# A change to a kernel

A Trainium2 kernel in Tile. Each change is traced through the code before it is run; then its result is given, and at the end why.

## The inputs

From the reference program:

~~~python
D_MODEL = 1024
BATCH = 1
SEQ = 2048
DEPTH = 1
HEAD_DIM = 64
HEADS_PER_GROUP = 8
ATTN_GROUPS = ((128, 1), (512, 4), (2048, 16))
N_GROUPS = len(ATTN_GROUPS)
N_ATTN_HEADS = N_GROUPS * HEADS_PER_GROUP
ATTN_WIDTH = HEADS_PER_GROUP * HEAD_DIM
QKV_WIDTH = N_GROUPS * 3 * ATTN_WIDTH
BLOCK = 128
POOL_WINDOWS = (2, 4, 8, 16)
POOL_GROUPS = len(POOL_WINDOWS)
POOL_WIDTH = D_MODEL // 2
PGW = POOL_WIDTH // POOL_GROUPS
NUM_BUCKETS = 32
MAX_DISTANCE = 2048
EPS = 1e-6
SPLIT_SIZES = (QKV_WIDTH, ATTN_WIDTH, POOL_WIDTH, POOL_WIDTH, D_MODEL, D_MODEL)
SPLIT_POINTS = (QKV_WIDTH,
                QKV_WIDTH + ATTN_WIDTH,
                QKV_WIDTH + ATTN_WIDTH + POOL_WIDTH,
                QKV_WIDTH + ATTN_WIDTH + 2 * POOL_WIDTH,
                QKV_WIDTH + ATTN_WIDTH + 2 * POOL_WIDTH + D_MODEL)
IN_WIDTH = QKV_WIDTH + ATTN_WIDTH + 2 * POOL_WIDTH + 2 * D_MODEL
kernel_name = "hybrid_dilated_attn_pool_gated_block"
def setup_inputs(seed: int = 0) -> dict:
    key = jax.random.key(seed)
    ks = jax.random.split(key, 14)
    f32 = jnp.float32
    nrm = lambda k, shape, s: (jax.random.normal(k, shape, f32) * s).astype(f32)
    return {
        "x": nrm(ks[0], (BATCH, SEQ, D_MODEL), 1.0),
        "c": nrm(ks[1], (BATCH, D_MODEL), 1.0),
        "norm_g": 1.0 + nrm(ks[2], (DEPTH, D_MODEL), 0.05),
        "w_ada": nrm(ks[3], (DEPTH, D_MODEL, 3 * D_MODEL), 0.5 * D_MODEL ** -0.5),
        "b_ada": nrm(ks[4], (DEPTH, 3 * D_MODEL), 0.01),
        "w_in": nrm(ks[5], (DEPTH, D_MODEL, IN_WIDTH), D_MODEL ** -0.5),
        "pool_w": nrm(ks[6], (DEPTH, POOL_GROUPS, PGW, PGW), PGW ** -0.5),
        "pool_scale": 1.0 + nrm(ks[7], (DEPTH, POOL_WIDTH), 0.1),
        "w_attn_br": nrm(ks[8], (DEPTH, ATTN_WIDTH, D_MODEL), ATTN_WIDTH ** -0.5),
        "w_pool_br": nrm(ks[9], (DEPTH, POOL_WIDTH, D_MODEL), POOL_WIDTH ** -0.5),
        "w_out": nrm(ks[10], (DEPTH, D_MODEL, D_MODEL), D_MODEL ** -0.5),
        "rel_bias": nrm(ks[11], (NUM_BUCKETS, N_ATTN_HEADS), 0.5),
        "final_g": 1.0 + nrm(ks[12], (D_MODEL,), 0.05),
    }
def setup_inputs(seed=0):
    import zlib
    import numpy as np
    out = dict(_drawn_inputs(seed))
    spreads = {}
    factors = {'norm_g': 3.259, 'b_ada': 8.0}
    for name, (base, spread) in spreads.items():
        noise = np.random.default_rng([zlib.crc32(name.encode()), seed]).standard_normal(out[name].shape)
        drawn = base * np.exp(spread * noise) if base else spread * noise
        out[name] = __import__('jax').numpy.asarray(drawn.astype(out[name].dtype))
    for name, factor in factors.items():
        out[name] = (out[name] * factor).astype(out[name].dtype)
    return out
~~~

## The kernel

This version passes the check below.

~~~python
from contextlib import ExitStack
from itertools import chain, islice
import numpy as np
import concourse.bass as bass
import concourse.tile as tile
from concourse import mybir
from concourse.masks import make_identity
from concourse._compat import with_exitstack
F32 = mybir.dt.float32
F32R = mybir.dt.float32r
AF = mybir.ActivationFunctionType
ALU = mybir.AluOpType
AX = mybir.AxisListType
PSUM = bass.MemoryType.PSUM
DRAM = bass.MemoryType.DRAM
P = 128
S = 2048
D = 1024
HALF = 1024
KC = D // P
NH = 8
EPS = 1e-6
NEG = -1e30
OFF_Z, OFF_U, OFF_ZP, OFF_GA, OFF_GP = 4608, 5120, 5632, 6144, 7168
WINS = (2, 4, 8, 16)
STEP = (1, 4, 8)
NHIST = (1, 4, 8)
GORDER = (1, 2, 0)
PAD = 16
FW = 383
RW = 132
NBIG = 34
def buckets():
    n = np.arange(S + 1)
    nf = np.maximum(n, 1).astype(np.float32)
    large = 16 + (np.log(nf / np.float32(16)) / np.float32(np.log(S / 16)) * np.float32(16)).astype(np.int32)
    return np.where(n < 16, n, np.minimum(large, 31))
def bucket_table():
    bucket = buckets()
    tab = np.zeros((33, 3, FW), np.float32)
    for g in range(3):
        for s in range(FW):
            e = 255 - s
            if 0 <= e <= (128, 128, 256)[g] and (g < 2 or e % 2 == 0):
                tab[bucket[e * STEP[g]], g, s] = 1.0
            else:
                tab[32, g, s] = NEG
    return tab
def prev_masks():
    k, q = np.arange(P)[:, None], np.arange(P)[None]
    return np.concatenate([k > q, (k + q) % 2 == 1], axis=1).astype(np.float32)
def stream():
    seq = []
    for hp in range(4):
        for g in GORDER:
            b = g * 1536 + hp * P
            seq += [("in", b + 512, "col"), ("in", b, "col"), ("in", b + 1024, "col")]
    seq += [("in", OFF_U + c * P, "col") for c in range(4)]
    seq += [("in", OFF_ZP + c * P, "col") for c in range(4)]
    for off, br in ((OFF_GP, "pbr"), (OFF_GA, "abr")):
        if br == "abr":
            seq += [("in", OFF_Z + c * P, "col") for c in range(4)]
        for u in range(4):
            seq += [("in", off + u * 256, "col"), (br, u * 256, "wide0"), ("in", off + u * 256 + P, "col")]
    seq += [("out", n * 256, k) for n in range(4) for k in ("wide0", "wide1")]
    return seq
def pack_weights(w):
    res = []
    for src, c0, kind in stream():
        a = w[src].reshape(-1, P, w[src].shape[1])
        if kind == "col":
            a = a[:, :, c0:c0 + P]
        else:
            k0 = 4 * int(kind[-1])
            a = a[k0:k0 + 4, :, c0:c0 + 256]
        res.append(a.transpose(1, 0, 2).reshape(P, 1024))
    return np.stack(res)
def tview(ap, g, t):
    if g == 0:
        return ap[:, t * P:(t + 1) * P]
    if g == 1:
        n, r = divmod(t, 4)
        return ap[:, 512 * n + r:512 * (n + 1):4]
    return ap[:, t::8]
def by_tile(ap, g):
    return ap if g == 0 else ap.rearrange("p (i r) -> p r i", r=STEP[g])
def kslot(g, t):
    if g == 1:
        n, r = divmod(t, 4)
        return r * 256 + n * P
    return t * P
def run(*gens):
    for g in gens:
        for _ in g:
            pass
def weave(main, n_main, side, n_side, skip=0):
    done = 0
    for i, _ in enumerate(main):
        while i >= skip and done < (i + 1 - skip) * n_side // (n_main - skip):
            done += 1
            next(side, None)
def mixed(main, side):
    for _ in main:
        next(side, None)
        yield
@with_exitstack
def block_kernel(ctx: ExitStack, tc: tile.TileContext, x, cols, b_gate, w_ada, wpk, pool_w, rel_bias, final_g, onehot,
                 cntw, prevs, out):
    nc = tc.nc
    const = ctx.enter_context(tc.tile_pool(name="const", bufs=1))
    big = ctx.enter_context(tc.tile_pool(name="big", bufs=NBIG))
    wp = ctx.enter_context(tc.tile_pool(name="wp", bufs=1))
    att = ctx.enter_context(tc.tile_pool(name="att", bufs=2))
    sm = ctx.enter_context(tc.tile_pool(name="sm", bufs=4))
    dram = ctx.enter_context(tc.tile_pool(name="dram", bufs=1, space=DRAM))
    ps_mm = ctx.enter_context(tc.tile_pool(name="ps_mm", bufs=2, space=PSUM))
    ps_qk = ctx.enter_context(tc.tile_pool(name="ps_qk", bufs=2, space=PSUM))
    ps_t = ctx.enter_context(tc.tile_pool(name="ps_t", bufs=1, space=PSUM))
    ps_o = ctx.enter_context(tc.tile_pool(name="ps_o", bufs=1, space=PSUM))
    et = mybir.EngineType
    start = ExitStack()
    start.enter_context(tc.manual_schedule(engines={et.PE, et.SP, et.DVE, et.Activation, et.Pool}))
    cnt = [0]
    pending_stores = []
    freed = []
    def store(dst, src, wait=4):
        pending_stores.append([wait, dst, src])
    def tick(n=1):
        for p in pending_stores:
            p[0] -= n
        freed[:] = [i - 1 for i in freed]
        while freed and freed[0] <= 0:
            freed.pop(0)
            fetch_part()
        while pending_stores and pending_stores[0][0] <= 0:
            _, dst, src = pending_stores.pop(0)
            nc.sync.dma_start(out=dst, in_=src)
    def b4(dtype=F32, name="b", n=HALF):
        cnt[0] += 1
        return big.tile([P, n], dtype, name=f"{name}{cnt[0]}", tag="b")
    def mm():
        return ps_mm.tile([P, HALF], F32, name="mm", tag="mm")
    def tp():
        return ps_t.tile([P, 512], F32, name="tp", tag="tp")
    seq = stream()
    n_blocks = len(seq)
    first_out = n_blocks - 8
    order = (list(range(n_blocks)) + list(range(first_out, n_blocks))) * 2
    raws, parts, state = {}, {}, {"raw": 0, "part": 0, "used": 0}
    def fetch_raw():
        i = state["raw"]
        if i < len(order):
            t = wp.tile([P, HALF], F32, name="wraw", tag="wraw", bufs=2)
            nc.sync.dma_start(out=t, in_=wpk[order[i]])
            raws[i] = t
            state["raw"] += 1
    def fetch_part(copy=nc.vector.tensor_copy):
        i = state["part"]
        if i >= 2 * len(order):
            return
        b, q = divmod(i, 2)
        raw = raws[b][:, q * 512:(q + 1) * 512]
        hi = wp.tile([P, 512], F32R, name="whi", tag="whi", bufs=6)
        lo = wp.tile([P, 512], F32R, name="wlo", tag="wlo", bufs=6)
        copy(out=hi, in_=raw)
        nc.gpsimd.tensor_tensor(out=lo, in0=raw, in1=hi.bitcast(F32), op=ALU.subtract)
        parts[i] = (hi, lo)
        state["part"] += 1
        if q == 1:
            del raws[b]
            fetch_raw()
    def take(kind):
        b = state["used"]
        state["used"] += 1
        assert seq[order[b]][2] == kind, (seq[order[b]], kind)
        n = P if kind == "col" else 256
        res = []
        for q in range(2):
            hi, lo = parts.pop(2 * b + q)
            res += [(hi[:, i:i + n], lo[:, i:i + n]) for i in range(0, 512, n)]
        return res
    def free():
        freed.append(2)
    def split(dst_hi, dst_lo, src, eng=nc.gpsimd):
        nc.scalar.copy(out=dst_hi, in_=src)
        eng.tensor_tensor(out=dst_lo, in0=src, in1=dst_hi.bitcast(F32), op=ALU.subtract)
    def mm3(ps, wparts, mparts, csl=slice(0, P), frees=True):
        nk = len(wparts)
        for k in range(nk):
            whi, wlo = wparts[k][0][:, csl], wparts[k][1][:, csl]
            mhi, mlo = mparts[k]
            for j, (w, m) in enumerate(((whi, mhi), (whi, mlo), (wlo, mhi))):
                for n in range(2):
                    nc.tensor.matmul(ps[:, n * 512:(n + 1) * 512], lhsT=w, rhs=m[:, n * 512:(n + 1) * 512],
                                     start=(k == 0 and j == 0), stop=(k == nk - 1 and j == 2))
            if frees and k in (nk // 2 - 1, nk - 1):
                free()
            tick()
            yield
    ident = const.tile([P, P], F32, name="ident")
    make_identity(nc, ident)
    ones = const.tile([P, P], F32, name="ones")
    nc.vector.memset(ones, 1.0)
    col = const.tile([P, 36], F32, name="col")
    nc.sync.dma_start(out=col, in_=cols)
    c_col, ng_col, bsh_col, bsc_col, psc_col = (col[:, a:b] for a, b in ((0, 8), (8, 16), (16, 24), (24, 32), (32, 36)))
    cw = const.tile([P, 4, 16], F32, name="cw")
    prevm = const.tile([P, 2, P], mybir.dt.bfloat16, name="prevm")
    mhalf = const.tile([P, 1], F32, name="mhalf")
    nc.vector.memset(mhalf, -0.5)
    def load_x(h, p, dst):
        nc.sync.dma_start(out=dst, in_=x[h * HALF + p * P:h * HALF + (p + 1) * P, :])
    def rstd(ssq, eng=nc.vector):
        ms = sm.tile([P, 1], F32, name="ms")
        eng.tensor_scalar(out=ms, in0=ssq, scalar1=1.0 / D, scalar2=EPS, op0=ALU.mult, op1=ALU.add)
        r = sm.tile([P, 1], F32, name="r")
        nc.gpsimd.tensor_tensor(out=r, in0=ms, in1=mhalf, op=ALU.pow)
        return r
    def new_x(h, p):
        xt = b4(name="x")
        load_x(h, p, xt)
        return xt
    def x_norm(xt):
        junk = att.tile([P, D], mybir.dt.bfloat16, name="junk", tag="l", bufs=3)
        ssq = sm.tile([P, 1], F32, name="ssq")
        nc.scalar.activation(out=junk, in_=xt, func=AF.Square, accum_out=ssq)
        r = rstd(ssq, nc.gpsimd)
        nc.vector.tensor_scalar(out=xt, in0=xt, scalar1=r, scalar2=None, op0=ALU.mult)
        return xt
    btab = dram.tile([3, NH, P, 256], F32, name="btab")
    fd = dram.tile([3, NH, FW], F32, name="fd")
    rb = const.tile([33, 24], F32, name="rb")
    nc.vector.memset(rb, 1.0)
    nc.sync.dma_start(out=rb[0:32, :], in_=rel_bias)
    oh = b4(name="oh")
    oh2 = b4(name="oh")
    nc.sync.dma_start(out=oh[0:33, :2 * FW], in_=onehot[:, :2 * FW])
    nc.sync.dma_start(out=oh2[0:33, :FW], in_=onehot[:, 2 * FW:])
    def offset_rows():
        for g in range(3):
            src = oh2[0:33, :FW] if g == 2 else oh[0:33, g * FW:(g + 1) * FW]
            ps = bank(g)
            nc.tensor.matmul(ps[0:NH, :FW], lhsT=rb[:, g * NH:(g + 1) * NH], rhs=src, start=True, stop=True)
            f = b4(name="fs")[:NH, :FW]
            nc.scalar.copy(out=f, in_=ps[0:NH, :FW])
            nc.sync.dma_start(out=fd[g], in_=f)
    def bias_tables():
        for g in GORDER:
            src = bass.AP(tensor=fd.tensor, offset=fd.offset + g * NH * FW + 127, ap=[[FW, NH], [-1, P], [1, 256]])
            nc.sync.dma_start(out=btab[g], in_=src)
    wav = w_ada.rearrange("(k p) n -> p k n", p=P)
    def bank(i):
        if i % 4 < 2:
            return ps_qk.tile([P, 512], F32, name="hp", tag="qk")
        return tp() if i % 4 == 2 else ps_o.tile([P, 512], F32, name="ops", tag="ops")
    def transposed_x(tiles, p0, hp_):
        n = len(tiles) * P
        for k in range(KC):
            ps = bank(k)
            for j, xt in enumerate(tiles):
                nc.tensor.transpose(ps[:, j * P:(j + 1) * P], xt[:, k * P:(k + 1) * P], ident)
            if len(hp_) == k:
                hp_.append((b4(F32R, "hhi"), b4(F32R, "hlo")))
            hi, lo = (t[:, p0 * P:p0 * P + n] for t in hp_[k])
            t = att.tile([P, 512], F32, name="hraw", tag="l", bufs=3)[:, :n]
            nc.scalar.activation(out=t, in_=ps[:, :n], func=AF.Identity, scale=gmul[:, k:k + 1],
                                 bias=shift_c[:, k:k + 1])
            nc.vector.tensor_copy(out=hi, in_=t)
            (nc.gpsimd if k % 2 else nc.vector).tensor_tensor(out=lo, in0=t, in1=hi.bitcast(F32), op=ALU.subtract)
            yield
    xT = [b4(name="xT") for _ in range(KC)]
    def raw_x(q, k):
        ps = bank(k)
        for j in range(4):
            nc.tensor.transpose(ps[:, j * P:(j + 1) * P], xs[4 * q + j][:, k * P:(k + 1) * P], ident)
        nc.scalar.copy(out=xT[k][:, q * 512:(q + 1) * 512], in_=ps)
    shift_c = const.tile([P, KC], F32, name="shift_c")
    scale_c = const.tile([P, KC], F32, name="scale_c")
    gmul = const.tile([P, KC], F32, name="gmul")
    hparts = []
    xs = [new_x(0, p) for p in range(8)]
    def ada_load(b):
        ts = []
        for q in range(4):
            t = b4(name="wada")
            for j in range(2):
                nc.sync.dma_start(out=t.rearrange("p (k j n) -> p k j n", j=2, n=256)[:, :, j, :],
                                  in_=wav[:, 2 * q:2 * q + 2, j * D + b * 256:j * D + b * 256 + 256])
            ts.append(t)
        return ts
    def ada_add(acc, t, k):
        if k == 0:
            nc.vector.tensor_scalar(out=acc, in0=t, scalar1=c_col[:, 0:1], scalar2=None, op0=ALU.mult)
        else:
            nc.vector.scalar_tensor_tensor(out=acc, in0=t, scalar=c_col[:, k:k + 1], in1=acc, op0=ALU.mult, op1=ALU.add)
    def ada_sum(ts, acc, ks):
        for k in ks:
            ada_add(acc, ts[k // 2][:, (k % 2) * 512:(k % 2) * 512 + 512], k)
    def ada_columns(b, acc):
        ps = bank(2 + b % 2)
        for i in range(4):
            nc.tensor.matmul(ps[:, i:i + 1], lhsT=acc[:, i * P:(i + 1) * P], rhs=ones[:, 0:1], start=(i == 0),
                             stop=(i == 3))
        bs = slice(2 * b, 2 * b + 2)
        nc.vector.tensor_tensor(out=scale_c[:, bs], in0=ps[:, 2:4], in1=bsc_col[:, bs], op=ALU.add)
        nc.vector.scalar_tensor_tensor(out=gmul[:, bs], in0=scale_c[:, bs], scalar=1.0, in1=ng_col[:, bs], op0=ALU.add,
                                       op1=ALU.mult)
        nc.vector.tensor_tensor(out=shift_c[:, bs], in0=ps[:, 0:2], in1=bsh_col[:, bs], op=ALU.add)
    def h_chunk(k, eng):
        t = xT[k]
        nc.scalar.activation(out=t, in_=t, func=AF.Identity, scale=gmul[:, k:k + 1], bias=shift_c[:, k:k + 1])
        hi, lo = b4(F32R, "hhi"), b4(F32R, "hlo")
        nc.scalar.copy(out=hi, in_=t)
        eng.tensor_tensor(out=lo, in0=t, in1=hi.bitcast(F32), op=ALU.subtract)
        hparts.append((hi, lo))
    def tile_constants():
        pm = b4(name="pm", n=2 * P)
        nc.sync.dma_start(out=pm, in_=prevs)
        nc.gpsimd.tensor_copy(out=prevm.rearrange("k m q -> k (m q)"), in_=pm)
    def next_h(hp_, tiles):
        for p in range(0, 8, 2):
            for i, _ in enumerate(transposed_x(tiles[p:p + 2], p, hp_)):
                if p and p < 6 and i in (3, 4):
                    x_norm(tiles[p + i - 1])
                yield
            if p < 4:
                tiles += [new_x(1, p + 4), new_x(1, p + 5)]
    kh = [[dram.tile([NHIST[g], P, 2, P], F32, name=f"kh{g}_{q}") for q in range(4)] for g in range(3)]
    vh = [[dram.tile([NHIST[g], P, P], F32, name=f"vh{g}_{q}") for q in range(4)] for g in range(3)]
    attn_d = [dram.tile([P, 4, HALF], F32, name=f"attn_d{h}") for h in range(2)]
    rows = [[dram.tile([HALF, 2, RW], F32, name=f"rows{h}_{q}") for q in range(4)] for h in range(2)]
    ucar = const.tile([P, 4, PAD], F32, name="ucar")
    gate_d = dram.tile([P, D], F32, name="gate_d")
    def first_unit(res):
        g = GORDER[0]
        blocks = [ada_load(0)]
        fetch_raw()
        fetch_raw()
        for b in range(1, 4):
            blocks.append(ada_load(b))
        accs = [b4(name="ada")[:, :512] for _ in range(4)]
        for p in range(6):
            x_norm(xs[p])
        for k in range(2):
            raw_x(0, k)
        x_norm(xs[6])
        ada_sum(blocks[0], accs[0], range(2))
        for k in range(2, 4):
            raw_x(0, k)
        x_norm(xs[7])
        for k in range(4, 8):
            raw_x(0, k)
        offset_rows()
        ada_sum(blocks[0], accs[0], range(2, 8))
        for k in range(8):
            raw_x(1, k)
        ada_columns(0, accs[0])
        for _ in range(6):
            fetch_part()
        ada_sum(blocks[1], accs[1], range(2))
        wts = [take("col") for _ in range(3)]
        kp, qp = mm(), mm()
        vp = [ps_qk.tile([P, 512], F32, name="vp", tag="qk") for _ in range(2)]
        dsts = [[kp[:, :512], kp[:, 512:]], [qp[:, :512], qp[:, 512:]], vp]
        def products(k, bs):
            hhi, hlo = hparts[k]
            for b in bs:
                whi, wlo = wts[b][k]
                for j, (w, m) in enumerate(((whi, hhi), (whi, hlo), (wlo, hhi))):
                    for n in range(2):
                        nc.tensor.matmul(dsts[b][n], lhsT=w, rhs=m[:, n * 512:(n + 1) * 512],
                                         start=(k == 0 and j == 0), stop=(k == KC - 1 and j == 2))
        for b in range(4):
            h_chunk(2 * b, nc.gpsimd if 0 < b < 3 else nc.vector)
            if b < 3:
                ada_sum(blocks[b + 1], accs[b + 1], range(4 if b else 2, 8))
            if b < 2:
                ada_sum(blocks[b + 2], accs[b + 2], range(4))
            h_chunk(2 * b + 1, nc.gpsimd if b < 3 else nc.vector)
            if 0 < b < 3:
                ada_columns(b + 1, accs[b + 1])
            products(2 * b, range(2))
            if b == 0:
                ada_columns(b + 1, accs[b + 1])
            products(2 * b, range(2, 3))
            tick()
            products(2 * b + 1, range(3))
            if b % 2:
                for _ in range(3):
                    free()
            tick()
        tick()
        bias_tables()
        nc.sync.dma_start(out=cw, in_=cntw)
        put_k(0, g, 0, kp, res)
        put_q(g, qp, res)
        vT = res["vT"] = b4(name="vT")
        for n in range(2):
            nc.scalar.copy(out=vT.rearrange("p (r n i) -> p n r i", r=4, n=2)[:, n],
                           in_=vp[n].rearrange("p (i r) -> p r i", r=4))
        load_bias(g, 0, res)
    def by_slot(t, g):
        return t if g == 0 else t.rearrange("p (r i) -> p r i", r=STEP[g])
    def put_k(h, g, hp, ps, res):
        nh = NHIST[g]
        khi, klo = b4(F32R, "khi"), b4(F32R, "klo")
        nc.scalar.copy(out=by_slot(khi, g), in_=by_tile(ps, g))
        nc.vector.tensor_tensor(out=by_slot(klo, g), in0=by_tile(ps, g), in1=by_slot(khi, g).bitcast(F32),
                                op=ALU.subtract)
        if h == 0:
            for i, t in enumerate((khi, klo)):
                if g == 1:
                    src = t.rearrange("p (r n i) -> p r n i", r=4, n=2)[:, :, 1, :]
                else:
                    src = t[:, HALF - nh * P:].rearrange("p (t i) -> p t i", i=P)
                store(kh[g][hp][:, :, i, :].rearrange("t p i -> p t i"), src.bitcast(F32))
        res["k"] = khi, klo
    def put_q(g, ps, res):
        qhi, qlo = b4(F32R, "qhi"), b4(F32R, "qlo")
        nc.scalar.activation(out=by_slot(qhi, g), in_=by_tile(ps, g), func=AF.Copy, scale=0.125)
        nc.vector.scalar_tensor_tensor(out=by_slot(qlo, g), in0=by_tile(ps, g), scalar=0.125,
                                       in1=by_slot(qhi, g).bitcast(F32), op0=ALU.mult, op1=ALU.subtract)
        res["q"] = qhi, qlo
    def load_bias(g, hp, res):
        bt = res["bias"] = att.tile([P, 2, 256], F32, name="bias", tag="bias", bufs=2)
        nc.sync.dma_start(out=bt, in_=btab[g, 2 * hp:2 * hp + 2].rearrange("h q k -> q h k"))
    def unit(h, g, hp, hparts, res):
        ps = mm()
        yield from mm3(ps, take("col"), hparts)
        put_k(h, g, hp, ps, res)
        ps = mm()
        yield from mm3(ps, take("col"), hparts)
        put_q(g, ps, res)
        load_bias(g, hp, res)
        ps = mm()
        yield from mm3(ps, take("col"), hparts)
        vT = res["vT"] = b4(name="vT")
        nc.scalar.copy(out=by_slot(vT, g), in_=by_tile(ps, g))
    def attention(h, g, hp, res):
        ks, qs = res["k"], res["q"]
        v = b4(name="v")
        vcur = [v[:, t * P:(t + 1) * P] for t in range(8)]
        bt = res["bias"]
        edge = lambda t: g == 2 or (g == 1 and t < 4) or (g == 0 and t == 0)
        st = [{} for _ in range(8)]
        if g == 0:
            attnT = b4(name="attnT")
        def prefetch(t):
            if t >= 8:
                return
            d = st[t]
            d["prev"] = None
            if h == 1 and edge(t):
                ht = {0: 0, 1: t % 4, 2: t}[g]
                d["kh"] = att.tile([P, 2, 256], F32R, name="khist", tag="khist", bufs=3)
                nc.sync.dma_start(out=d["kh"][:, :, 0:P].bitcast(F32), in_=kh[g][hp][ht])
                k0 = kslot(g, t)
                for i in range(2):
                    nc.sync.dma_start(out=d["kh"][:, i, P:256].bitcast(F32), in_=ks[i][:, k0:k0 + P].bitcast(F32))
                d["prev"] = att.tile([P, P], F32, name="vhist", tag="vhist", bufs=4)
                nc.sync.dma_start(out=d["prev"], in_=vh[g][hp][ht])
            elif not edge(t):
                d["prev"] = vcur[t - (1, 4)[g]]
        def flip(q):
            ps = tp()
            for t in range(4 * q, 4 * q + 4):
                k0 = kslot(g, t)
                nc.tensor.transpose(ps[:, (t % 4) * P:(t % 4) * P + P], res["vT"][:, k0:k0 + P], ident)
            nc.scalar.copy(out=v[:, q * 512:(q + 1) * 512], in_=ps)
            for t in range(4 * q, 4 * q + 4) if h == 0 else ():
                i = t - 8 + NHIST[g]
                if i >= 0 and g < 2:
                    store(vh[g][hp][i], vcur[t])
                elif i >= 0:
                    for j in range(2):
                        store(vh[g][hp][i][1 - j::2], vcur[t][j::2])
        def logits(t):
            d = st[t]
            if g == 0:
                d["row3"] = sm.tile([P, 3, RW], F32, name="row3", tag="row3", bufs=5)
                nc.sync.dma_start(out=d["row3"][:, 0:2, :], in_=rows[h][hp][t * P:(t + 1) * P])
                d["rw"] = d["row3"][:, 2, :]
            else:
                d["rw"] = sm.tile([P, RW], F32, name="row", tag="row", bufs=5)
            nk = d["nk"] = P if h == 0 and edge(t) else 256
            l = d["l"] = att.tile([P, 2, 256], F32, name="l", tag="l", bufs=3)
            rw = d["rw"]
            k0 = kslot(g, t)
            if nk == P:
                keys = [k[:, k0:k0 + P] for k in ks]
            elif not edge(t):
                keys = [k[:, k0 - P:k0 + P] for k in ks]
            else:
                keys = [d["kh"][:, i, :] for i in range(2)]
            qt = [q[:, k0:k0 + P] for q in qs]
            qks = [ps_qk.tile([P, 512], F32, name="qk", tag="qk") for _ in range(2)]
            for j, (qi, ki) in enumerate(((0, 0), (1, 0), (0, 1))):
                for i in range(2):
                    a = slice(64 * i, 64 * i + 64)
                    nc.tensor.matmul(qks[i][:, :nk], lhsT=qt[qi][a], rhs=keys[ki][a], start=(j == 0), stop=(j == 2))
            nm = rw[:, 128:130]
            for i in range(2):
                nc.vector.tensor_tensor_reduce(out=l[:, i, :nk], in0=qks[i][:, :nk], in1=bt[:, i, 256 - nk:],
                                               scale=-1.0, scalar=1e38, op0=ALU.add, op1=ALU.min,
                                               accum_out=nm[:, i:i + 1])
            for i in range(2):
                nc.scalar.activation(out=l[:, i, :nk], in_=l[:, i, :nk], func=AF.Exp, scale=-1.0,
                                     bias=nm[:, i:i + 1], accum_out=rw[:, 130 + i:131 + i])
            if nk == 256:
                prev, cur = l[:, :, 0:P], l[:, :, P:256]
                if g < 2:
                    d["far"] = sm.tile([P, 2], F32, name="far")
                    junk = att.tile([P, P], mybir.dt.bfloat16, name="dot", tag="dot", bufs=1)
                    nc.vector.tensor_tensor(out=cur, in0=cur, in1=prev, op=ALU.add)
                    for i in range(2):
                        nc.vector.tensor_tensor_reduce(out=junk, in0=prev[:, i, :], in1=ident, scale=1.0, scalar=0.0,
                                                       op0=ALU.mult, op1=ALU.add, accum_out=d["far"][:, i:i + 1])
                else:
                    for i in range(2):
                        nc.vector.tensor_tensor(out=cur[:, :, i::2], in0=cur[:, :, i::2], in1=prev[:, :, 1 - i::2],
                                                op=ALU.add)
        def transposed(t):
            d = st[t]
            nk = d["nk"]
            pps = tp()[:, :256].rearrange("p (i q) -> p i q", i=2)
            for i in range(2):
                nc.tensor.transpose(pps[:, i, :], d["l"][:, i, nk - P:nk], ident)
            pT = d["pT"] = att.tile([P, 2, 2, P], F32, name="pT", tag="pT", bufs=2)
            nc.scalar.copy(out=pT[:, 1], in_=pps)
            if nk == 256:
                m = prevm[:, g // 2, :].unsqueeze(1).broadcast_to([P, 2, P])
                nc.gpsimd.tensor_tensor(out=pT[:, 0], in0=pT[:, 1], in1=m, op=ALU.mult)
                nc.gpsimd.tensor_tensor(out=pT[:, 1], in0=pT[:, 1], in1=pT[:, 0], op=ALU.subtract)
                if g < 2:
                    vd = d["vd"] = att.tile([P, P], F32, name="vd", tag="vd", bufs=2)
                    nc.gpsimd.tensor_tensor(out=vd, in0=d["prev"], in1=vcur[t], op=ALU.subtract)
        def output(t):
            d = st[t]
            ops = ps_o.tile([P, 512], F32, name="ops", tag="ops")
            full = d["nk"] == 256
            vs = [(1, vcur[t])] + ([(0, d["prev"])] if full else [])
            for i in range(2):
                hs = slice(i * 64, (i + 1) * 64)
                for b, vv in vs:
                    nc.tensor.matmul(ops[:, hs], lhsT=d["pT"][:, b, i, :], rhs=vv[:, hs], start=(b == 1),
                                     stop=(b == 0 or not full))
            rw = d["rw"]
            if full and g < 2:
                for i in range(2):
                    hs = slice(i * 64, (i + 1) * 64)
                    nc.vector.scalar_tensor_tensor(out=rw[:, hs], in0=d["vd"][:, hs], scalar=d["far"][:, i:i + 1],
                                                   in1=ops[:, hs], op0=ALU.mult, op1=ALU.add)
            else:
                nc.vector.tensor_copy(out=rw[:, 0:P], in_=ops[:, :P])
            if g:
                dst = rows[h][hp][:, g - 1, :]
                if g == 1:
                    n, r = divmod(t, 4)
                    dst = dst[512 * n + r:512 * (n + 1):4, :]
                else:
                    dst = dst[t::8, :]
                store(dst, rw, 2)
                return
            row = d["row3"]
            nm, den = row[:, :, 128:130], row[:, :, 130:132]
            mn = sm.tile([P, 1, 2], F32, name="mn")
            nc.vector.tensor_reduce(out=mn.rearrange("p o h -> p (o h)"), in_=nm.rearrange("p g h -> p h g"),
                                    axis=AX.X, op=ALU.min)
            e = sm.tile([P, 3, 2], F32, name="e")
            nc.vector.tensor_tensor(out=e, in0=mn.broadcast_to([P, 3, 2]), in1=nm, op=ALU.subtract)
            nc.scalar.activation(out=e, in_=e, func=AF.Exp)
            wd = sm.tile([P, 3, 2], F32, name="wd")
            nc.vector.tensor_tensor(out=wd, in0=e, in1=den, op=ALU.mult)
            sd = sm.tile([P, 1, 2], F32, name="sd")
            nc.vector.tensor_reduce(out=sd.rearrange("p o h -> p (o h)"), in_=wd.rearrange("p g h -> p h g"),
                                    axis=AX.X, op=ALU.add)
            nc.vector.reciprocal(out=sd, in_=sd)
            nc.vector.tensor_tensor(out=e, in0=e, in1=sd.broadcast_to([P, 3, 2]), op=ALU.mult)
            ov = row[:, :, 0:P].rearrange("p g (h c) -> p g h c", c=64)
            nc.vector.tensor_tensor(out=ov, in0=ov, in1=e.unsqueeze(3).broadcast_to([P, 3, 2, 64]), op=ALU.mult)
            nc.vector.tensor_tensor(out=row[:, 0, 0:P], in0=row[:, 0, 0:P], in1=row[:, 1, 0:P], op=ALU.add)
            nc.vector.tensor_tensor(out=row[:, 0, 0:P], in0=row[:, 0, 0:P], in1=row[:, 2, 0:P], op=ALU.add)
        def joined(t):
            aps = tp() if t < 7 else ps_o.tile([P, 512], F32, name="ops", tag="ops")
            nc.tensor.transpose(aps[:, :P], st[t]["row3"][:, 0, 0:P], ident)
            nc.scalar.copy(out=attnT[:, t * P:(t + 1) * P], in_=aps[:, :P])
        prefetch(0)
        prefetch(1)
        yield
        for s in range(12):
            if s < 8:
                prefetch(s + 2)
                logits(s)
                yield
            if s < 2:
                flip(s)
                yield
            if 1 <= s < 9:
                transposed(s - 1)
                yield
            if 2 <= s < 10:
                output(s - 2)
                yield
            if g == 0 and 4 <= s:
                joined(s - 4)
                yield
        if g == 0:
            store(attn_d[h][:, hp, :], attnT)
    def sigmoid(ps):
        s = b4(name="sg")
        nc.scalar.activation(out=s, in_=ps, func=AF.Sigmoid)
        return s
    def msplit(m, eng=nc.gpsimd):
        hi, lo = b4(F32R, "mhi"), b4(F32R, "mlo")
        nc.scalar.copy(out=hi, in_=m)
        eng.tensor_tensor(out=lo, in0=m, in1=hi.bitcast(F32), op=ALU.subtract)
        return [(hi[:, j * 512:(j + 1) * 512], lo[:, j * 512:(j + 1) * 512]) for j in range(2)]
    def branch(hparts, gated, merged, mparts=None):
        add = bool(merged)
        if not add:
            merged += [[], []]
        for u in range(4):
            if not add:
                for q in range(2):
                    merged[q].append(b4(name="mg"))
            for j in range(2):
                ps = mm()
                yield from mm3(ps, take("col"), hparts)
                sg = sigmoid(ps)
                if j == 0:
                    wb = take("wide0")
                elif u == 3 and add:
                    for i in range(3):
                        mparts += msplit(merged[0][i])
                ps = mm()
                yield from mm3(ps, wb, gated, slice(j * P, (j + 1) * P), frees=(j == 1))
                msl = slice(j * 512, j * 512 + 512)
                for q in range(2):
                    psl = slice(q * 512, q * 512 + 512)
                    if not add:
                        nc.vector.tensor_tensor(out=merged[q][u][:, msl], in0=ps[:, psl], in1=sg[:, psl], op=ALU.mult)
                    else:
                        nc.vector.tensor_tensor(out=sg[:, psl], in0=ps[:, psl], in1=sg[:, psl], op=ALU.mult)
                        m = merged[q][u][:, msl]
                        (nc.vector if u == 3 else nc.gpsimd).tensor_tensor(out=m, in0=m, in1=sg[:, psl], op=ALU.add)
        if add:
            mparts += msplit(merged[0][3])
    def pool_in(h, hparts, pooled, todo):
        for gi in range(4):
            ps = mm()
            for _ in mm3(ps, take("col"), hparts):
                next(todo[0], None) if todo else None
                yield
            cur = b4(name="u0")
            nc.scalar.copy(out=cur, in_=ps)
            todo[:] = [chain(*todo, pool_sums(h, gi, cur, pooled))]
    def pool_sums(h, gi, u0, pooled):
        pad = ucar[:, gi, :]
        if h == 0:
            pad = sm.tile([P, PAD], F32, name="pad", tag="pad")
            nc.vector.memset(pad, 0.0)
            nc.vector.tensor_copy(out=ucar[:, gi, :], in_=u0[:, HALF - PAD:])
        cur = u0
        d = 1
        while d < WINS[gi]:
            nxt = b4(name="us")
            nc.vector.tensor_tensor(out=nxt[:, d:], in0=cur[:, d:], in1=cur[:, :HALF - d], op=ALU.add)
            nc.vector.tensor_tensor(out=nxt[:, :d], in0=cur[:, :d], in1=pad[:, PAD - d:], op=ALU.add)
            if 2 * d < WINS[gi]:
                npad = sm.tile([P, PAD], F32, name="pad", tag="pad")
                nc.vector.tensor_tensor(out=npad[:, 2 * d - 1:], in0=pad[:, 2 * d - 1:], in1=pad[:, d - 1:PAD - d],
                                        op=ALU.add)
                pad = npad
            cur = nxt
            d *= 2
            yield
        if h == 0:
            nc.vector.tensor_tensor(out=cur[:, :PAD], in0=cur[:, :PAD], in1=cw[:, gi, :], op=ALU.mult)
        nc.vector.scalar_tensor_tensor(out=cur, in0=cur, scalar=1.0 / WINS[gi], in1=u0, op0=ALU.mult, op1=ALU.subtract)
        yield
        phi, plo = b4(F32R, "phi"), b4(F32R, "plo")
        split(phi, plo, cur)
        pooled.append((phi, plo))
        yield
    def pool_weights():
        pw = b4(name="pw", n=512)
        nc.sync.dma_start(out=pw.rearrange("c (g e) -> c g e", e=P), in_=pool_w.rearrange("g c e -> c g e"))
        pwh = b4(F32R, "pwh", 512)
        pwl = b4(F32R, "pwl", 512)
        split(pwh, pwl, pw)
        return pwh, pwl
    def pool_out(hparts, pooled, gated, pwh, pwl, todo):
        for gi in range(4):
            ps = mm()
            for _ in mm3(ps, take("col"), hparts):
                next(todo[0], None)
                yield
            assert len(pooled) > gi
            sg = sigmoid(ps)
            nc.vector.tensor_tensor(out=sg, in0=ps, in1=sg, op=ALU.mult)
            phi, plo = pooled[gi]
            gsl = slice(gi * P, (gi + 1) * P)
            for q in range(2):
                sl = slice(q * 512, (q + 1) * 512)
                ps = bank(q)
                for i, (w, m) in enumerate(((pwh, phi), (pwh, plo), (pwl, phi))):
                    nc.tensor.matmul(ps, lhsT=w[:, gsl], rhs=m[:, sl], start=(i == 0), stop=(i == 2))
                nc.vector.scalar_tensor_tensor(out=sg[:, sl], in0=ps, scalar=psc_col[:, gi:gi + 1], in1=sg[:, sl],
                                               op0=ALU.mult, op1=ALU.mult)
            ghi, glo = b4(F32R, "gphi"), b4(F32R, "gplo")
            split(ghi, glo, sg)
            gated.append((ghi, glo))
    def attn_gate(h, hparts, gated):
        for c in range(4):
            ps = mm()
            yield from mm3(ps, take("col"), hparts)
            sg = sigmoid(ps)
            nc.vector.tensor_tensor(out=sg, in0=ps, in1=sg, op=ALU.mult)
            at = b4(name="at")
            nc.sync.dma_start(out=at, in_=attn_d[h][:, c, :])
            nc.gpsimd.tensor_tensor(out=at, in0=at, in1=sg, op=ALU.mult)
            ghi, glo = b4(F32R, "gahi"), b4(F32R, "galo")
            split(ghi, glo, at)
            gated.append((ghi, glo))
    def gate_rows():
        bg = b4(name="bg")
        nc.sync.dma_start(out=bg, in_=b_gate.partition_broadcast(P))
        acc = b4(name="ada")
        ts = []
        for k in range(KC + 2):
            if k < KC:
                ts.append(b4(name="wada"))
                nc.sync.dma_start(out=ts[k], in_=wav[:, k, 2 * D:])
            if k >= 2:
                ada_add(acc, ts[k - 2], k - 2)
            yield
        for _ in range(4):
            yield
        for n in range(2):
            sl = slice(n * 512, (n + 1) * 512)
            ps = tp()
            nc.tensor.matmul(ps, lhsT=ones, rhs=acc[:, sl], start=True, stop=True)
            nc.vector.tensor_tensor(out=bg[:, sl], in0=ps, in1=bg[:, sl], op=ALU.add)
            yield
        nc.sync.dma_start(out=gate_d, in_=bg)
    def out_half(h, q, mparts, rows_bc):
        gate_bc, fg_bc = rows_bc
        lag = 2 - h * q
        ys, ssqs = [], []
        for p in range(4):
            y = b4(name="y")
            load_x(h, 4 * q + p, y)
            ys.append(y)
            ssqs.append(sm.tile([P, 4], F32, name="ssq4"))
        def finish(n, p, t):
            y = ys[p][:, n * 256:(n + 1) * 256]
            (nc.gpsimd if n < 2 else nc.vector).tensor_tensor(out=y, in0=y, in1=t, op=ALU.add)
            nc.scalar.activation(out=t, in_=y, func=AF.Square, accum_out=ssqs[p][:, n:n + 1])
        def normed(p):
            y = ys[p]
            ssq = sm.tile([P, 1], F32, name="ssq")
            nc.vector.tensor_reduce(out=ssq, in_=ssqs[p], axis=AX.X, op=ALU.add)
            r = rstd(ssq, nc.gpsimd)
            yo = b4(name="yo")
            nc.vector.tensor_tensor(out=yo, in0=y, in1=fg_bc, op=ALU.mult)
            nc.scalar.activation(out=yo, in_=yo, func=AF.Copy, scale=r)
            t0 = h * HALF + (4 * q + p) * P
            store(out[t0:t0 + P, :], yo, 2)
        for n in range(4):
            wo = take("wide0") + take("wide1")
            pst = mm()
            def product(k, p, fresh, last, pos):
                mhi, mlo = (t[:, p * P:(p + 1) * P] for t in mparts[k])
                for i, (st, mv) in enumerate(((mhi, wo[k][0]), (mhi, wo[k][1]), (mlo, wo[k][0]))):
                    nc.tensor.matmul(pst[:, pos:pos + 256], lhsT=st, rhs=mv, start=(fresh and i == 0),
                                     stop=(last and i == 2))
            if n < 3:
                for k in range(KC):
                    for p in range(4):
                        product(k, p, k == 0 and p % 2 == 0, k == KC - 1 and p % 2 == 1, p * 256)
                    if k % 2:
                        free()
                    tick()
                    yield
                t = b4(name="yt").rearrange("p (t c) -> p t c", c=256)
                gn = gate_bc[:, n * 256:(n + 1) * 256].unsqueeze(1).broadcast_to([P, 4, 256])
                nc.vector.tensor_tensor(out=t, in0=pst.rearrange("p (t c) -> p t c", c=256), in1=gn, op=ALU.mult)
                for p in range(4):
                    finish(n, p, t[:, p, :])
            else:
                for p in range(4):
                    if p:
                        pst = mm()
                    for k in range(KC):
                        product(k, p, k == 0, k == KC - 1, 0)
                        if p == 3 and k % 2:
                            free()
                        if k % 4 == 3:
                            tick()
                            yield
                    t = att.tile([P, 256], F32, name="yt", tag="pT", bufs=2)
                    nc.vector.tensor_tensor(out=t, in0=pst[:, :256], in1=gate_bc[:, n * 256:],
                                            op=ALU.mult)
                    finish(n, p, t)
                    if p >= lag:
                        normed(p - lag)
                for p in range(4 - lag, 4):
                    normed(p)
    for h in range(2):
        queue, n_queue = iter(()), 0
        gates = gate_rows() if h == 0 else iter(())
        for hp in range(4):
            for g in GORDER:
                res = {}
                if not (h or hp) and g == GORDER[0]:
                    first_unit(res)
                    start.close()
                    ctx.enter_context(tc.manual_schedule(engines={et.PE, et.SP}))
                    tile_constants()
                else:
                    main = unit(h, g, hp, hparts, res)
                    weave(mixed(main, gates) if hp or g == GORDER[-1] else main, 24, queue, n_queue, 1)
                    run(queue)
                queue = attention(h, g, hp, res)
                n_queue = 28 if g else 36
        pooled, merged, gated = [], [], []
        pwh, pwl = pool_weights()
        todo = []
        weave(pool_in(h, hparts, pooled, todo), 32, queue, n_queue)
        run(queue)
        run(pool_out(hparts, pooled, gated, pwh, pwl, todo))
        run(branch(hparts, gated, merged))
        gated = []
        run(attn_gate(h, hparts, gated))
        m0 = []
        run(branch(hparts, gated, merged, m0))
        rows_bc = b4(name="gate"), b4(name="fg")
        nc.sync.dma_start(out=rows_bc[0], in_=gate_d)
        nc.sync.dma_start(out=rows_bc[1], in_=final_g.partition_broadcast(P))
        mparts = []
        xs1, hparts = [], [] if h == 0 else hparts
        def ahead():
            for i in range(4):
                if h == 0:
                    xs1.append(new_x(1, i))
                yield
            for i in range(4):
                mparts.extend(msplit(merged[1][i], nc.vector))
                yield
                if h == 0:
                    x_norm(xs1[i])
                yield
        side = ahead()
        weave(out_half(h, 0, m0, rows_bc), 32, side, 12, 2)
        run(side)
        if h == 0:
            side = next_h(hparts, xs1)
            weave(out_half(h, 1, mparts, rows_bc), 32, side, 32, 1)
            run(side)
        else:
            run(out_half(h, 1, mparts, rows_bc))
    tick(100)
_OUT_SHAPE = (S, D)
def kernel(**inputs):
    import concourse.bacc as _bacc
    import concourse.tile as _tile
    from concourse import mybir as _mybir
    from concourse.bass_utils import run_bass_kernel_spmd as _run
    v = {k: np.asarray(a) for k, a in inputs.items()}
    chunks = lambda a: a.reshape(-1, P).T
    b_ada = v["b_ada"][0]
    cols = np.concatenate([chunks(v["c"][0]), chunks(v["norm_g"][0]), chunks(b_ada[:D]), chunks(b_ada[D:2 * D]),
                           chunks(v["pool_scale"][0])], axis=1)
    cntw = np.stack([np.float32(w) / np.minimum(np.arange(1, PAD + 1), w).astype(np.float32) for w in WINS])
    wpk = pack_weights({"in": v["w_in"][0], "abr": v["w_attn_br"][0], "pbr": v["w_pool_br"][0], "out": v["w_out"][0]})
    arrs = {
        "x": v["x"][0], "cols": cols, "b_gate": b_ada[2 * D:], "w_ada": v["w_ada"][0], "wpk": wpk,
        "pool_w": v["pool_w"][0], "rel_bias": v["rel_bias"], "final_g": v["final_g"],
        "onehot": bucket_table().reshape(33, 3 * FW),
        "cntw": np.ascontiguousarray(np.broadcast_to(cntw, (P, 4, PAD))),
        "prevs": prev_masks(),
    }
    nc = _bacc.Bacc("TRN2", target_bir_lowering=False, num_devices=1)
    arrays, args = {}, []
    for name, a in arrs.items():
        a = np.ascontiguousarray(a)
        arrays[f"in_{name}_dram"] = a
        args.append(nc.dram_tensor(f"in_{name}_dram", a.shape, _mybir.dt.from_np(a.dtype), kind="ExternalInput").ap())
    args.append(nc.dram_tensor("out_0_dram", _OUT_SHAPE, F32, kind="ExternalOutput").ap())
    with _tile.TileContext(nc) as tc:
        block_kernel(tc, *args)
    r = _run(nc, [arrays], core_ids=[0])
    return r.results[0]["out_0_dram"].reshape(1, S, D)
~~~

## The check

Each version is built for the chip and then run in the instruction-level simulator with its race detector on. The run must end, and the outputs must be finite and agree with the reference within bounds. A version can fail by a data race, a semaphore race, a deadlock, NaN or inf, wrong values, a read of memory that it has not written, or a refusal by the build. The simulator fills memory that was never written with NaN and refuses most reads of bytes that still belong to an earlier tile. Tile gives a tile its slot at its first write; tiles of one tag take their slots in the order in which the code first writes them, while other ready work may be reordered; a deadlock over slots is found when the kernel is built.

## Change 1, to the kernel above

~~~diff
--- before.py
+++ after.py
@@ -150,12 +150,13 @@
     def fetch_raw():
         i = state["raw"]
         if i < len(order):
-            t = wp.tile([P, HALF], F32, name="wraw", tag="wraw", bufs=2)
+            t = b4(name="wraw") if i == 2 else wp.tile([P, HALF], F32, name="wraw", tag="wraw", bufs=2)
             nc.sync.dma_start(out=t, in_=wpk[order[i]])
             raws[i] = t
             state["raw"] += 1
-    def fetch_part(copy=nc.vector.tensor_copy):
-        i = state["part"]
+    def fetch_part(i=None, copy=nc.vector.tensor_copy):
+        if i is None:
+            i = state["part"]
         if i >= 2 * len(order):
             return
         b, q = divmod(i, 2)
@@ -165,7 +166,7 @@
         copy(out=hi, in_=raw)
         nc.gpsimd.tensor_tensor(out=lo, in0=raw, in1=hi.bitcast(F32), op=ALU.subtract)
         parts[i] = (hi, lo)
-        state["part"] += 1
+        state["part"] = max(state["part"], i + 1)
         if q == 1:
             del raws[b]
             fetch_raw()
@@ -174,11 +175,10 @@
         state["used"] += 1
         assert seq[order[b]][2] == kind, (seq[order[b]], kind)
         n = P if kind == "col" else 256
-        res = []
-        for q in range(2):
-            hi, lo = parts.pop(2 * b + q)
-            res += [(hi[:, i:i + n], lo[:, i:i + n]) for i in range(0, 512, n)]
-        return res
+        return halves(2 * b, n) + halves(2 * b + 1, n)
+    def halves(i, n):
+        hi, lo = parts.pop(i)
+        return [(hi[:, j:j + n], lo[:, j:j + n]) for j in range(0, 512, n)]
     def free():
         freed.append(2)
     def split(dst_hi, dst_lo, src, eng=nc.gpsimd):
@@ -241,11 +241,11 @@
             src = oh2[0:33, :FW] if g == 2 else oh[0:33, g * FW:(g + 1) * FW]
             ps = bank(g)
             nc.tensor.matmul(ps[0:NH, :FW], lhsT=rb[:, g * NH:(g + 1) * NH], rhs=src, start=True, stop=True)
-            f = b4(name="fs")[:NH, :FW]
+            f = att.tile([P, 512], F32, name="fs", tag="l", bufs=3)[:NH, :FW]
             nc.scalar.copy(out=f, in_=ps[0:NH, :FW])
             nc.sync.dma_start(out=fd[g], in_=f)
-    def bias_tables():
-        for g in GORDER:
+    def bias_tables(gs):
+        for g in gs:
             src = bass.AP(tensor=fd.tensor, offset=fd.offset + g * NH * FW + 127, ap=[[FW, NH], [-1, P], [1, 256]])
             nc.sync.dma_start(out=btab[g], in_=src)
     wav = w_ada.rearrange("(k p) n -> p k n", p=P)
@@ -301,6 +301,8 @@
         for i in range(4):
             nc.tensor.matmul(ps[:, i:i + 1], lhsT=acc[:, i * P:(i + 1) * P], rhs=ones[:, 0:1], start=(i == 0),
                              stop=(i == 3))
+        return ps
+    def ada_scale(b, ps):
         bs = slice(2 * b, 2 * b + 2)
         nc.vector.tensor_tensor(out=scale_c[:, bs], in0=ps[:, 2:4], in1=bsc_col[:, bs], op=ALU.add)
         nc.vector.scalar_tensor_tensor(out=gmul[:, bs], in0=scale_c[:, bs], scalar=1.0, in1=ng_col[:, bs], op0=ALU.add,
@@ -334,8 +336,8 @@
     def first_unit(res):
         g = GORDER[0]
         blocks = [ada_load(0)]
-        fetch_raw()
-        fetch_raw()
+        for _ in range(3):
+            fetch_raw()
         for b in range(1, 4):
             blocks.append(ada_load(b))
         accs = [b4(name="ada")[:, :512] for _ in range(4)]
@@ -354,35 +356,38 @@
         ada_sum(blocks[0], accs[0], range(2, 8))
         for k in range(8):
             raw_x(1, k)
-        ada_columns(0, accs[0])
-        for _ in range(6):
-            fetch_part()
-        ada_sum(blocks[1], accs[1], range(2))
-        wts = [take("col") for _ in range(3)]
+        ps = ada_columns(0, accs[0])
+        for i in (0, 2, 4):
+            fetch_part(i)
+        ada_scale(0, ps)
+        bias_tables(GORDER[:1])
+        load_bias(g, 0, res)
+        wts = [halves(i, P) for i in (0, 2, 4)]
+        state["used"] += 3
         kp, qp = mm(), mm()
         vp = [ps_qk.tile([P, 512], F32, name="vp", tag="qk") for _ in range(2)]
         dsts = [[kp[:, :512], kp[:, 512:]], [qp[:, :512], qp[:, 512:]], vp]
-        def products(k, bs):
+        def products(k, js):
             hhi, hlo = hparts[k]
-            for b in bs:
-                whi, wlo = wts[b][k]
-                for j, (w, m) in enumerate(((whi, hhi), (whi, hlo), (wlo, hhi))):
+            for j in js:
+                for b in range(3):
+                    w, m = (wts[b][k][j == 1], hlo if j == 2 else hhi)
                     for n in range(2):
                         nc.tensor.matmul(dsts[b][n], lhsT=w, rhs=m[:, n * 512:(n + 1) * 512],
                                          start=(k == 0 and j == 0), stop=(k == KC - 1 and j == 2))
         for b in range(4):
-            h_chunk(2 * b, nc.gpsimd if 0 < b < 3 else nc.vector)
+            h_chunk(2 * b, nc.vector if b == 0 else nc.gpsimd)
+            if b == 0:
+                for i in (1, 3, 5):
+                    fetch_part(i, nc.scalar.copy)
+                for w, q in zip(wts, (1, 3, 5)):
+                    w += halves(q, P)
+            h_chunk(2 * b + 1, nc.gpsimd if b < 3 else nc.vector)
             if b < 3:
-                ada_sum(blocks[b + 1], accs[b + 1], range(4 if b else 2, 8))
-            if b < 2:
-                ada_sum(blocks[b + 2], accs[b + 2], range(4))
-            h_chunk(2 * b + 1, nc.gpsimd if b < 3 else nc.vector)
-            if 0 < b < 3:
-                ada_columns(b + 1, accs[b + 1])
-            products(2 * b, range(2))
-            if b == 0:
-                ada_columns(b + 1, accs[b + 1])
-            products(2 * b, range(2, 3))
+                ada_sum(blocks[b + 1], accs[b + 1], range(8))
+            products(2 * b, range(3))
+            if b < 3:
+                ada_scale(b + 1, ada_columns(b + 1, accs[b + 1]))
             tick()
             products(2 * b + 1, range(3))
             if b % 2:
@@ -390,7 +395,7 @@
                     free()
             tick()
         tick()
-        bias_tables()
+        bias_tables(GORDER[1:])
         nc.sync.dma_start(out=cw, in_=cntw)
         put_k(0, g, 0, kp, res)
         put_q(g, qp, res)
@@ -398,7 +403,6 @@
         for n in range(2):
             nc.scalar.copy(out=vT.rearrange("p (r n i) -> p n r i", r=4, n=2)[:, n],
                            in_=vp[n].rearrange("p (i r) -> p r i", r=4))
-        load_bias(g, 0, res)
     def by_slot(t, g):
         return t if g == 0 else t.rearrange("p (r i) -> p r i", r=STEP[g])
     def put_k(h, g, hp, ps, res):
~~~

### Trace

1. The hunks in order.
 - `fetch_raw`: block 2 goes into a `b4` tile (tag "b", 34 slots); every other block keeps tag "wraw", `bufs=2`.
 - `fetch_part`: takes an explicit index; `state["part"]` becomes a maximum.
 - `take`/`halves`: the part slicing is factored out.
 - `offset_rows`: `f` moves from tag "b" to tag "l" (3 slots of 2 KiB). `bias_tables` takes a list of groups.
 - `ada_columns` returns its PSUM tile; `ada_scale` does the adds.
 - `first_unit`: three raw fetches up front; parts 0, 2, 4 then 1, 3, 5; the bias of group 1 loaded early; products reordered by `j`; ada sums moved.
 - The late `load_bias` is removed.

2. Part indices. `fetch_part(0)`, `(2)`, `(4)` read columns 0:512 of raws 0, 1, 2, all fetched. `state["part"]` goes 1, 3, 5, stays 5 for parts 1 and 3, and ends at 6. `whi`/`wlo` have six slots for six parts. `wts[b]` holds four entries, then `w += halves(q, P)` makes eight before `products(0, ...)`. `state["used"] += 3` matches. This closes.

3. Products. `wts[b][k][j == 1]` with `hlo if j == 2 else hhi` gives hi·hhi, lo·hhi, hi·hlo: the same three terms as before. `start` falls on k=0, j=0 and `stop` on k=7, j=2, each of the six destinations a bank of its own. No fault in the values.

4. Ada order. `ada_scale(0, ps)` precedes `h_chunk(0)`, and `ada_scale(b + 1, ...)` precedes the next trip's `h_chunk(2b+2)`; `accs[b + 1]` is summed over all 8 k before `ada_columns`. The columns `bs` cover 2b and 2b+1, which are the ones read. Closed.

5. Bias. `offset_rows` writes all of `fd` before `bias_tables(GORDER[:1])`, and `load_bias(g, 0, res)` follows the write of `btab[1]`; these are DRAM tiles with tracked accesses. `fs` in tag "l" is [128, 512] fp32, 2048 bytes, as large as `l`. Closed.

6. Slots of tag "b". Is the extra raw tile one too many near `raw_x(0, 7)`? Held: 2 `oh`, 8 `xs`, 15 `wada` after the first is summed, 1 raw, 1 acc, 7 `xT`: 34. `xT[7]` needs one more. The transposes for k=7 write PSUM only, and their completion releases `xs[0..3]`, so the copy then gets a slot. This closes.

7. Slots of tag "wraw". How many raws are now outstanding? In the old code two are fetched first, and each odd part of block b fetches b+2, whose slot (that of block b) has just had its last reader. Now raws 0, 1, 2 are fetched; part 1 fetches raw 3 (slot of 0), part 3 fetches raw 4 (slot of 1), part 5 fetches raw 5. Raw 2 was in tag "b", so its release gives tag "wraw" nothing. Raw 5 must have the slot of raw 3, whose readers, parts 6 and 7, come later in the code. From here on the odd part of block b issues raw b+3, which needs block b+1 to be fully read.

8. What does that stall? `nc.sync.dma_start(out=t, in_=wpk[order[i]])` is on SP, and SP is kept in written order by `manual_schedule`, in `start` and afterwards. Everything later on SP in the same `manual_schedule` region stands behind the raw fetch until part 2(b+1)+1 is copied. That part needs a `whi` slot; with six slots, in the attention units part i takes the slot of part i-6, released by main matmuls on PE, whose order is also fixed.

9. First unit. Raw 5 waits for parts 6 and 7. Frees at b=1 lead to `fetch_part` 6, 7, 8 in the first tick of b=2. Their `whi` slots come from parts 0, 2, 4, read by products k=0..3. Nothing behind raw 5 on SP is needed by those. Raw 6 waits for parts 8 and 9, raw 8 for 12 and 13. The moved `load_bias` is ahead of them, so `logits(0)` of group 1 can run in the next unit. Survives here.

10. Steady state with numbers. In `mm3`, `free()` at k=7 appends 2; the tick at k=7 makes it 1 and the tick at k=0 of the next block makes it 0. So the odd part of block m+3 and raw m+6 are issued at k=0 of block m+1. Raw m+6 waits for part 2(m+4)+1, which reuses the `whi` slot of part 2(m+1)+1, read by the matmuls of k=4..7 of block m+1. SP is therefore blocked until PE has passed k=7 of that same block.

11. Does PE need a later SP transfer before k=7? Take h=1, the unit of g=2, hp=0, woven with the attention of g=1. `weave(..., 24, queue, 28, 1)` allows i·28//23 side steps: one at i=1, two at i=2. At i=0 the tick puts the blocked raw on SP. At i=1 `prefetch(0)` and `prefetch(1)` put `nc.sync.dma_start(out=d["kh"][:, :, 0:P]...` behind it, since `h == 1 and edge(t)` holds for t<4. At i=2 `logits(0)` puts on PE matmuls whose `keys = [d["kh"][:, i, :] ...]`. The matmuls of i=4..7 are queued after these.

12. The cycle: PE waits in `logits(0)` for the history load; that load waits on SP behind raw m+6; the raw waits for the slot of raw m+4; its release waits for part 2(m+4)+1; that part waits for a `whi` slot; the slot waits for PE's k=7. Could another order escape it? PE and SP are both fixed, and `wraw` has only two slots. Could the offset of one extra raw have vanished by h=1? Each odd part fetches exactly one raw, until `i < len(order)` ends it, so the offset stays.

13. In the first half, the `row` stores (5 slots) and `row3` loads also queue behind such a raw, and may close a similar cycle earlier; that depends on finer timing.

14. Forecast. Values, indices, bias order and tag "b" all close. The certain fault is the third outstanding raw in a two-slot tag, closing a loop over slots between SP and PE, at the latest in the second half. The builder's scheduler should meet it as a deadlock before any run.

Verdict before the run: it deadlocks (chance of passing: 6 in 100).

### Result

The version deadlocked.

~~~text
DeadlockException: Deadlock detected!
Tile pad_6664 (needed by I-6665, InstTensorTensor from kernel.py::675) is waiting for a slot of tag 'pad' (without tag= or offset=, a tile's tag is its name) of pool 'sm' (bufs=4); all of that tag's slots are held by pad_6248, pad_6453, pad_6459, pad_6658.
Tile wraw_1192 (needed by I-1193, InstDMACopy from kernel.py::154) is waiting for a slot of tag 'wraw' (without tag= or offset=, a tile's tag is its name) of pool 'wp' (bufs=2); all of that tag's slots are held by wraw_1035, wraw_874.
Tile whi_1351 (needed by I-1353, InstTensorCopy from kernel.py::166) is waiting for a slot of tag 'whi' (without tag= or offset=, a tile's tag is its name) of pool 'wp' (bufs=6); all of that tag's slots are held by whi_1031, whi_1125, whi_1188, whi_1254, whi_870, whi_953.
Tile tp_1284 (needed by I-1285, InstMatmult from kernel.py::472) is waiting for a slot of tag 'tp' (without tag= or offset=, a tile's tag is its name) of pool 'ps_t' (bufs=1); all of that tag's slots are held by tp_1242.
If the tiles on a line above must be live at the same time, raise bufs= for their tag or give some of them another tag.
  line 894, in kernel: with _tile.TileContext(nc) as tc:
~~~

## Trying a fix

Steps 7, 8 and 10 found this: `wraw_1192` waits on `wraw_874` and `wraw_1035`, the release of `wraw_874` on `whi_1351`, and its slot on matmuls queued behind `tp_1284`. Skipping block 2's refill removes the third outstanding raw that tag "wraw" cannot hold.

~~~diff
--- before.py
+++ after.py
@@ -170,5 +170,6 @@
         if q == 1:
             del raws[b]
-            fetch_raw()
+            if b != 2:
+                fetch_raw()
     def take(kind):
         b = state["used"]
~~~

Part 1 fetches raw 3, part 3 raw 4, part 5 nothing, part 7 raw 5. From then on block b's odd part fetches raw b+2 into the slot it has just released, as in the passing kernel, and every raw is still fetched in order. Space is unchanged, and the 34 slots of tag "b" carried the first unit through this build. The remaining risk is a race or wrong value in the reordered first unit, which the deadlock kept from running. Chance of passing: 90 in 100.

The patched version passed the check.

The run confirms that the patched version builds, ends and passes with race detection on; it was not run on a chip. The patch cures the fault with no added wait. It gives up the third outstanding raw after block 2, but keeps the early fetch. That `wraw_874` is released through `whi_1351` is read from the code; the message names no such link.

## Why change 1 failed

The deciding rule, from the code and the tags that the build reports as full: on a queue held in written order, a refill must not wait for a slot whose release depends on work that itself waits for something behind the refill on that queue. Tying each refill to a release that returns a slot of its own tag is one way to keep to this. Before the change all raws shared tag "wraw", so each odd part's `fetch_raw()` took the slot just read, and SP never stood behind a raw that still needed later matmuls. Block 2's tile in tag "b" broke that pairing.

On a chip. The build stops while the instructions are being ordered, so no program exists and nothing reaches a chip.

The trace in hindsight. The forecast of a deadlock was right. Steps 7, 8 and 10 decided it, and the patched version, which differs only in block 2's refill, passes. Recounted: `fetch_part` at k=0 of block m+1 makes part 2m+7 and fetches raw m+6, which needs raw m+4; step 6's 34 also holds. In the attention units step 8's slot of part i-6 holds only from part 12 on: the first six parts are written in the order 0, 2, 4, 1, 3, 5, so parts 6 to 11 take their slots in that order, as step 9 counts for parts 6 to 8. The cycle of step 10 is not touched by this. Steps 11 and 12 built their cycle on `khist` in the second half; the message names no `khist`, and its low-numbered ids beside the `pad` tile make an earlier cycle likely. Whether it is the one that step 13 suspected stays open: the message lists neither `row` nor `row3` and leaves the SP link unnamed.

To carry over. When one tile of a rotating tag is moved to another pool or tag, check which slot the fetch triggered by its release will take. With DMA and matmul queues held in written order, a prefetch can otherwise wait on a slot freed only by work that needs a transfer behind it. Dropping that one fetch, as here, restores the pairing.
